# A change to a kernel

A Trainium2 kernel in raw Bass. Each change is traced through the code before it is run; then its result is given, and at the end why.

## The inputs

From the reference program:

~~~python
D_MODEL = 2048
BATCH = 1
SEQ = 256
DEPTH = 1
Q_BLOCK = 128
ROPE_THETA = 10000.0
NORM_EPS = 1e-6
MLA_HEADS = 8
MLA_NOPE_DIM = 128
MLA_ROPE_DIM = 64
MLA_V_DIM = 128
MLA_Q_LORA = 512
MLA_KV_LORA = 256
MLA_OUT = MLA_HEADS * MLA_V_DIM
DIFF_HEADS = 4
DIFF_HEAD_DIM = 128
DIFF_V_DIM = 2 * DIFF_HEAD_DIM
DIFF_W = DIFF_HEADS * 2 * DIFF_HEAD_DIM
DIFF_OUT = DIFF_HEADS * DIFF_V_DIM
MIX_WIDTH = MLA_OUT + DIFF_OUT
IN_SPLITS = (MLA_Q_LORA, MLA_KV_LORA, MLA_ROPE_DIM, DIFF_W, DIFF_W, DIFF_W)
IN_WIDTH = sum(IN_SPLITS)
MEM_TOKENS = 256
X_HEADS = 4
X_HEAD_DIM = 128
X_WIDTH = X_HEADS * X_HEAD_DIM
FFN_HIDDEN = int(math.ceil(8 * D_MODEL / 3 / 256) * 256)
PLE_DIM = 256
HEAD_DIM = 128
ATTN_HEADS = 8
RET_HEADS = 8
ATTN_WIDTH = ATTN_HEADS * HEAD_DIM
RET_WIDTH = RET_HEADS * HEAD_DIM
MIX_WIDTH_2 = ATTN_WIDTH + RET_WIDTH
IN_COLS = 3 * ATTN_WIDTH + 4 * RET_WIDTH
D_FF = -(-(8 * D_MODEL) // (3 * 256)) * 256
MOBA_BLOCK = 256
MOBA_TOPK = 3
MOBA_Q_CHUNK = 32
def setup_inputs(seed=0):
    out = dict(first_inputs(seed))
    for name, value in second_inputs(seed + 1).items():
        if name != "x":
            out[name + "_2"] = value
    return out
def setup_inputs(seed=0):
    import zlib
    import numpy as np
    out = dict(_drawn_inputs(seed))
    spreads = {}
    factors = {'g_q_lat': 8.0,
     'g_kv_lat': 8.0,
     'g_diff_sub': 3.783,
     'g_xattn': 8.0,
     'g_mem': 8.0,
     'g_ffn': 3.384,
     'q_norm_2': 8.0,
     'k_norm_2': 8.0,
     'g_ret_2': 2.997,
     'g_ple_2': 22.25,
     'b_ple_gate_2': 200.0}
    for name, (base, spread) in spreads.items():
        noise = np.random.default_rng([zlib.crc32(name.encode()), seed]).standard_normal(out[name].shape)
        drawn = base * np.exp(spread * noise) if base else spread * noise
        out[name] = __import__('jax').numpy.asarray(drawn.astype(out[name].dtype))
    for name, factor in factors.items():
        out[name] = (out[name] * factor).astype(out[name].dtype)
    return out
~~~

## The kernel

This version passes the check below. Parts that the changes do not touch are left out, as marked.

~~~python
from contextlib import ExitStack, contextmanager
import numpy as np
import concourse.bass as bass
from concourse import mybir
F32 = mybir.dt.float32
F32R = mybir.dt.float32r
I32 = mybir.dt.int32
ALU = mybir.AluOpType
ACT = mybir.ActivationFunctionType
AX = mybir.AxisListType
P = 128
T = 256
TT = T // P
D = 2048
KC = D // P
CB = 4
NB = CB * P
UK = 2
UE = UK * NB
RING = 4
MLA_H, NOPE, ROPE, Q_LAT, KV_LAT = 8, 128, 64, 512, 256
# ... lines 22 to 32 left out
BCOLS = CB * T
VECTORS = (("g_mix", KC), ("g_q_lat", Q_LAT // P), ("g_kv_lat", KV_LAT // P), ("g_xattn", KC), ("g_mem", KC),
# ... lines 35 to 37 left out
VCOL = {}
for _name, _n in VECTORS:
    VCOL[_name] = sum(n for m, n in VECTORS[:len(VCOL)])
VN = sum(n for _, n in VECTORS)
# ... lines 42 to 48 left out
C_IDENT, C_MASK, C_FREQ, C_N = 0, P, 2 * P, 2 * P + 4
U_IN = (Q_LAT + 512 + 3 * 1024) // NB * (KC // UK)
U_UQ = 3 * (Q_LAT // P // UK)
U_UKV = 4 * (KV_LAT // P // UK)
# ... lines 53 to 59 left out
AT_MEM = U_IN + U_UQ + U_UKV + RING
# ... lines 61 to 66 left out
        self.fixed, self.per, self.turn = 0, 0, None
# ... lines 68 to 97 left out
def two_blocks(nc: bass.Bass, stream, x_in, vectors, consts, tables, positions, out):
    with ExitStack() as ctx:
        def sb(name, shape, dt=F32):
            return ctx.enter_context(nc.sbuf_tensor(name, shape, dt))
        def sem(name):
            return ctx.enter_context(nc.semaphore(name))
        raw = sb("raw", [P, RING, UE])
        w_hi = sb("w_hi", [P, RING, UE], F32R)
        w_lo = sb("w_lo", [P, RING, UE], F32R)
        x = sb("x", [P, KC * T])
        norm_hi = sb("norm_hi", [P, KC * T], F32R)
        norm_lo = sb("norm_lo", [P, KC * T], F32R)
        mix_hi = sb("mix_hi", [P, KC * T], F32R)
        mix_lo = sb("mix_lo", [P, KC * T], F32R)
        heads = sb("heads", [P, 14 * BCOLS])
        tmp_a = sb("tmp_a", [P, BCOLS])
        tmp_b = sb("tmp_b", [P, BCOLS])
        tmp_c = sb("tmp_c", [P, BCOLS])
        tmp_d = sb("tmp_d", [P, BCOLS])
        tab = sb("tab", [P, 4 * T])
        vec = sb("vec", [P, VN + KC])
        con = sb("con", [P, C_N])
        ones = sb("ones", [P, P])
        r_main = sb("r_main", [P, T + TT])
        r_aux = heads[:, 54 * T:55 * T + TT]
        r_kv = tmp_d[:, 0:T + TT]
# ... lines 124 to 126 left out
        rowsum = sb("rowsum", [P, 3, 4])
        acc = ctx.enter_context(nc.psum_tensor("acc", [P, 2, BCOLS], F32))
        pt = ctx.enter_context(nc.psum_tensor("pt", [P, 2, 2 * T], F32))
        po = ctx.enter_context(nc.psum_tensor("po", [P, 2, 2 * T], F32))
# ... lines 131 to 137 stand in the diff
        raw_read = sem("raw_read")
        w_used = sem("w_used")
        block_taken = sem("block_taken")
        rows_ready = sem("rows_ready")
        squares_ready = sem("squares_ready")
        tile_squares = sem("tile_squares")
        sums_ready = sem("sums_ready")
        sums_done = sem("sums_done")
        ms_ready = sem("ms_ready")
        root_ready = sem("root_ready")
        inverse_ready = sem("inverse_ready")
        hi_ready = sem("hi_ready")
        kept_hi_ready = sem("kept_hi_ready")
        operand_ready = sem("operand_ready")
        swap_ready = sem("swap_ready")
        func_ready = sem("func_ready")
        heads_ready = sem("heads_ready")
        scores_done = sem("scores_done")
        nmax_ready = sem("nmax_ready")
        exp_ready = sem("exp_ready")
        probs_ready = sem("probs_ready")
        trans_done = sem("trans_done")
        probsT_ready = sem("probsT_ready")
        decayed_ready = sem("decayed_ready")
        head_done = sem("head_done")
        kept_ready = sem("kept_ready")
        head_split = sem("head_split")
        lam_ready = sem("lam_ready")
        out_ready = sem("out_ready")
        act_done = sem("act_done")
        dve_done = sem("dve_done")
        def chunks(t, first, n=CB):
            return t[:, first * T:(first + n) * T]
        def block_of(t, b):
            return t[:, bass.ds(b * BCOLS, BCOLS)]
        def by_chunk(ap):
            return ap.rearrange("p (c t) -> p c t", c=CB)
        def over_chunks(row):
            return row.rearrange("p (o t) -> p o t", o=1).broadcast_to([P, CB, T])
        def gain(name, c):
            return vec[:, bass.ds(c + VCOL[name], 1)]
        ident = con[:, C_IDENT:C_IDENT + P]
        mask = con[:, C_MASK:C_MASK + P]
        cos_w, sin_w = tab[:, 0:T], tab[:, T:2 * T]
        cos_n, sin_n = tab[:, 2 * T:3 * T], tab[:, 3 * T:4 * T]
        probs = (tmp_a, tmp_b, tmp_d)
        both_pt = pt[:, :, :].rearrange("p a b -> p (a b)")
        DQ, DK, DV, QN, QR, KN, MV, KR = 0, 8, 16, 24, 32, 36, 44, 52
# ... lines 186 to 188 left out
        NU = KC // UK
        NBD = D // NB
        ROTATED_FIRST, ROTATED_SECOND = 6, 8 + 2
        block = ctx.enter_context(nc.Block())
        @block.sync
        def _(sp):
# ... lines 195 to 203 stand in the diff
                    load(i * RING + (RING + s), s)
            for r in range(RAWS // RING * RING, RAWS):
                sp.wait_ge(raw_read, r - RING + 1)
                load(r, r % RING)
            for b in range(NBD):
                sp.wait_ge(out_ready, b + 1)
                sp.dma_start(block_of(out, b), block_of(x, b)).then_inc(out_stored, 16)
# ... lines 211 to 220 stand in the diff
        def _(pe):
            units, blocks, operands, seen, tiles, means, rotated, spreads = (Tally() for _ in range(8))
            job = [0]
            norm, mix = (norm_hi, norm_lo), (mix_hi, mix_lo)
            def unit_split():
                u = units.fixed - 1
                extra = (u >= AT_MEM) * N_MEM + (u >= AT_DECAY) * N_DECAY + (u >= AT_P) * N_P
                return units.value() + extra
            def one_block(n_units, act, k0=0, token_major=False, need=None, mid=None, mid_at=5):
                mids = mid if isinstance(mid, dict) else {mid_at: mid} if mid else {}
                act_hi, act_lo = act
                blocks.add()
                slot = (blocks.fixed - 1) % 2
                if blocks.fixed > 2:
                    pe.wait_ge(block_taken, blocks.value(2))
                for ki in range(n_units):
                    units.add()
                    s = (units.fixed - 1) % RING
                    pe.wait_ge(raw_read, unit_split())
                    if need:
                        pe.wait_ge(*need(ki))
                    for c in range(TT if token_major else CB):
                        for kk in range(UK):
                            k = k0 + ki * UK + kk
                            clear = ki == 0 and kk == 0 and (token_major or c % 2 == 0)
                            if token_major:
                                order = ((w_hi, act_hi), (w_lo, act_hi), (w_hi, act_lo))
                            else:
                                order = ((w_hi, act_hi), (w_hi, act_lo), (w_lo, act_hi))
                            for i, (w, a) in enumerate(order):
                                if token_major:
                                    last = pe.matmul(acc[:, slot, c * NB:(c + 1) * NB],
                                                     a[:, k * T + c * P:k * T + (c + 1) * P],
                                                     w[:, s, kk * NB:(kk + 1) * NB], start=clear and i == 0,
                                                     stop=ki == n_units - 1, skip_group_check=True)
                                else:
                                    last = pe.matmul(acc[:, slot, c * T:(c + 1) * T],
                                                     w[:, s, kk * NB + c * P:kk * NB + (c + 1) * P],
                                                     a[:, k * T:(k + 1) * T], start=clear and i == 0,
                                                     stop=ki == n_units - 1, skip_group_check=True)
                    last.then_inc(w_used, 1)
                    if ki in mids:
                        mids[ki]()
# ... lines 264 to 270 left out
            def means_read():
                if means.fixed:
                    pe.wait_ge(ms_ready, means.fixed)
# ... lines 274 to 289 left out
            def added_sums(both=False):
                return lambda: token_sums(tmp_c, CB, (sums_ready, seen.add(NBD)), both=both)
# ... lines 292 to 297 left out
            def head_sums(src, per=1):
                pe.wait_ge(tile_squares, tiles.add())
# ... lines 300 to 321 left out
            def operand_need(base):
                return lambda ki: (operand_ready, base + ki * UK // CB + 1)
# ... lines 324 to 388 left out
            def values(n):
# ... lines 390 to 396 left out
                prob_t = tmp_c[:, n % 2 * 2 * T:(n % 2 + 1) * 2 * T]
                first, width, wide = {"diff": (DV, 8 * P, 2), "mla": (MV, 8 * P, 1), "cross": (XV, 4 * P, 1),
# ... lines 399 to 408 left out
            def attend(n_jobs, at=None):
                n0 = job[0]
                pe.wait_ge(block_taken, blocks.fixed)
                if rotated.fixed:
                    pe.wait_ge(heads_ready, rotated.fixed)
                for i in range(n_jobs + 3):
                    if i < n_jobs:
                        scores(n0 + i)
                    if at and i in at:
                        at[i]()
                    if 2 <= i < n_jobs + 2:
# ... lines 420 to 429 stand in the diff
            one_block(NU, norm)
            one_block(NU, norm)
            one_block(NU, norm, token_major=True)
            one_block(NU, norm, token_major=True)
            operands.add(NBD + 2)
            for _ in range(3):
                one_block(Q_LAT // P // UK, mix, need=lambda ki: (operand_ready, NBD + 2))
            for i in range(4):
# ... lines 438 to 451 stand in the diff
            need = operand_need(operands.fixed)
            operands.add(NBD)
            mlp(need)
# ... lines 455 to 461 stand in the diff
            one_block(NU, norm, token_major=True)
            with turns(pe, 2, {units: 2 * NU, blocks: 2}):
                one_block(NU, norm)
                one_block(NU, norm)
            for b in range(4):
                one_block(NU, norm, token_major=b < 2)
# ... lines 468 to 470 left out
            operands.add(2)
            pe.wait_ge(operand_ready, operands.fixed)
            pe.wait_ge(head_split, nth(len(JOBS), SPLIT))
            residual(NU, mix, peel=True)
            need = operand_need(operands.fixed)
            operands.add(NBD)
            mlp(need)
            for _ in range(NBD):
                one_block(1, mix, need=lambda ki: (raw_read, AT_P + N_MEM + N_DECAY + N_P))
            residual(NU, norm, need=operand_need(operands.fixed), mid=added_sums())
            assert units.fixed == UNITS
        @block.scalar
        def _(act):
            raws, units, taken, rows, means, nmaxs = (Tally() for _ in range(6))
            job = [0]
            def take_raw():
                raws.add()
                at = raws.fixed - 1
                turn = at // RING + 1
                if raws.turn is not None:
                    turn = raws.turn * (raws.per // RING) + turn
                act.wait_ge(raw_landed[at % RING], turn * 16)
                return raw[:, at % RING, :]
            def split(n):
                for _ in range(n):
                    if units.turn is None and units.fixed == UNITS:
                        return
                    src = take_raw()
                    units.add()
                    if units.fixed > RING:
                        act.wait_ge(w_used, units.value(RING))
                    act.activation(w_hi[:, (units.fixed - 1) % RING, :], src, ACT.Copy).then_inc(w_hi_ready, 1)
# ... lines 503 to 508 stand in the diff
                act.wait_ge(rows_ready, rows.add())
            def hi_gained(src, dst, b, name, n=CB):
                for c in range(n):
                    last = act.activation(dst[:, bass.ds(b * BCOLS + c * T, T)], src[:, c * T:(c + 1) * T], ACT.Copy,
                                          scale=gain(name, b * CB + c))
                last.then_inc(hi_ready, 1)
            def squares(src):
                act.activation(tmp_a[:, :], src, ACT.Square).then_inc(squares_ready, 1)
            def swap(half):
                for a in range(0, P, 2 * half):
                    act.activation(tmp_b[a:a + half, :], tmp_a[a + half:a + 2 * half, :], ACT.Copy)
                    last = act.activation(tmp_b[a + half:a + 2 * half, :], tmp_a[a:a + half, :], ACT.Copy)
                last.then_inc(swap_ready, 1)
            def residual_block(b, name):
                wait_taken()
                squares(block_of(x, b))
                hi_gained(block_of(x, b), norm_hi, b, name)
            def residual(n_units, name, peel=0):
                for b in range(peel):
                    split(n_units)
                    residual_block(b, name)
                with turns(act, (NBD - peel) // 2, {units: 2 * n_units, raws: 2 * n_units, taken: 2}) as i:
                    for j in range(2):
                        split(n_units)
# ... lines 533 to 541 stand in the diff
                    taken.add()
                    wait_rows()
                    act.activation(block_of(mix_hi, i), tmp_b[:, :], ACT.Copy).then_inc(hi_ready, 1)
                for g, n in enumerate(GROUPS):
                    nd = n * CB // UK
# ... lines 547 to 551 left out
                    if g < len(GROUPS) - 1:
                        with turns(act, NBD // 2, {units: 2 * nd, raws: 2 * nd, taken: 2}):
# ... lines 554 to 557 left out
                    else:
                        for b in range(NBD):
                            split(nd)
                            wait_taken()
                            squares(block_of(x, b))
                            for c in range(CB):
                                last = act.activation(chunks(tmp_d, c, 1), chunks(x, b * CB + c, 1), ACT.Square,
                                                      scale=gain("g_final", b * CB + c))
                            last.then_inc(squares_ready, 1)
                            hi_gained(block_of(x, b), norm_hi, b, "g_both")
# ... lines 568 to 581 left out
            def copy_transposed(n):
# ... lines 583 to 588 left out
                dst = tmp_c[:, n % 2 * 2 * T:(n % 2 + 1) * 2 * T]
# ... lines 590 to 595 left out
            def keep(n):
# ... lines 597 to 602 left out
                else:
                    act.activation(chunks(mix_hi, h, 1), po[:, n % 2, 0:T], ACT.Copy).then_inc(hi_ready, 1)
# ... lines 605 to 616 left out
            def head_squares(src, dst, kept):
                act.wait_ge(kept_ready, kept)
                act.activation(dst, src, ACT.Square).then_inc(tile_squares, 1)
            def wait_scaled():
                act.wait_ge(ms_ready, means.add())
# ... lines 622 to 655 stand in the diff
                split(NU)
                wait_taken()
                swap(P // 2)
            split(2 * NU + 4)
# ... lines 660 to 665 left out
            attend(len(FIRST_JOBS), {
                6: lambda: head_squares(chunks(heads, DQ, 8), chunks(heads, DK, 8), DIFF_H),
                7: lambda: roots(r_head[:, :]),
                10: lambda: head_hi(8, chunks(heads, DQ, 8))})
            for m in range(N_MEM):
                src = take_raw()
# ... lines 672 to 693 stand in the diff
                split(2)
                roots(r_head[:, :])
                split(2)
                wait_scaled()
# ... lines 698 to 707 left out
            for b in range(2):
                split(NU)
                wait_taken()
                act.activation(tmp_b[:, :], tmp_a[:, :], ACT.Sigmoid).then_inc(func_ready, 1)
            raws.add(N_DECAY)
            ret_kept = DIFF_H + 4
            attend(len(SECOND_JOBS), {
                4: lambda: head_squares(chunks(heads, RQ), chunks(heads, RK), ret_kept),
                5: lambda: roots(r_head[:, :]),
                8: lambda: (means.add(), head_hi(8, chunks(heads, RQ), wait_rows),
                            head_squares(chunks(heads, RQ + 4), chunks(heads, RK + 4), ret_kept + 4)),
                9: lambda: roots(r_head[:, :]),
                12: lambda: (means.add(), head_hi(12, chunks(heads, RQ + 4), wait_rows))})
            residual(NU, "g_ffn_2")
            mlp("g_ple_2")
            src = take_raw()
            act.activation(mix_hi[:, 0:2 * T], src[:, 0:2 * T], ACT.Copy).then_inc(hi_ready, 1)
# ... lines 725 to 733 stand in the diff
                                          bias=gain("b_ple_gate_2", b * CB + c))
                last.then_inc(func_ready, 1)
            assert units.fixed == UNITS and raws.fixed == RAWS
        @block.vector
        def _(dve):
# ... lines 739 to 741 left out
            def link(ins):
                ins.then_inc(dve_done, 1)
                dve.wait_ge(dve_done, own.add())
            def next_raw():
                raws.add()
                return raw[:, (raws.fixed - 1) % RING, :]
            def split(n):
                for _ in range(n):
                    if units.turn is None and units.fixed == UNITS:
                        return
                    src = next_raw()
                    dve.wait_ge(w_hi_ready, units.add())
                    s = (units.fixed - 1) % RING
                    dve.tensor_tensor(w_lo[:, s, :], src, w_hi[:, s, :].bitcast(F32), ALU.subtract)\
                        .then_inc(raw_read, 1)
            def block_end(n_units):
                dve.wait_ge(w_used, ends.add(n_units))
                taken.add()
                return acc[:, (taken.fixed - 1) % 2, :]
# ... lines 761 to 763 left out
            def take_scaled(n_units, dst, r):
                src = block_end(n_units)
                took(dve.tensor_tensor(by_chunk(dst), by_chunk(src), over_chunks(r[:, 0:T]), ALU.mult))
            def take_token_major(n_units, first, width, b, r):
                src = block_end(n_units)
                for t in range(TT):
                    at = first * T + t * width + b * NB
                    last = dve.tensor_scalar(heads[:, at:at + NB], src[:, t * NB:(t + 1) * NB],
                                             r[:, T + t:T + t + 1], None, ALU.mult)
                took(last)
            def take_added(n_units, b):
                src = block_end(n_units)
                took(dve.tensor_tensor(block_of(x, b), block_of(x, b), src, ALU.add))
            def root_ready_of(r):
                dve.wait_ge(root_ready, roots_n.add())
                link(dve.reciprocal(r, r))
            def mean_squares(r, src, count, eps):
                dve.wait_ge(sums_done, sums.add())
                dve.tensor_scalar(r, src, 1.0 / count, eps, ALU.mult, ALU.add).then_inc(ms_ready, 1)
                means.add()
            def head_mean_squares(count, eps):
                mean_squares(r_head[:, :], pt[:, 0, 0:4 * TT], count, eps)
            def head_inverses(factor=None):
                dve.wait_ge(root_ready, roots_n.add())
                ins = dve.reciprocal(r_head[:, :], r_head[:, :])
                if factor is not None:
                    link(ins)
                    ins = dve.tensor_scalar(r_head[:, :], r_head[:, :], factor, None, ALU.mult)
                ins.then_inc(inverse_ready, 1)
            def scaled(ins):
                ins.then_inc(ms_ready, 1)
                dve.wait_ge(ms_ready, means.add())
            def token_norm(r, count, both=False):
# ... lines 797 to 802 stand in the diff
                    dve.wait_ge(sums_ready, added.value())
                dve.tensor_tensor(dst[:, :], dst[:, :], src[:, :], ALU.add).then_inc(sums_ready, 1)
                added.add()
# ... lines 806 to 808 left out
            def low_gained(src, dst, b, name, n=CB, first=0, done=operand_ready):
                dve.wait_ge(hi_ready, his.add())
                dst_hi, dst_lo = dst
                for c in range(n):
                    at = bass.ds(b * BCOLS + (first + c) * T, T)
                    last = dve.scalar_tensor_tensor(out=dst_lo[:, at], in0=src[:, c * T:(c + 1) * T],
                                                    scalar=gain(name, b * CB + c), in1=dst_hi[:, at].bitcast(F32),
                                                    op0=ALU.mult, op1=ALU.subtract)
                last.then_inc(done, 1)
            def rotate(dst, cos, sin):
                dve.wait_ge(swap_ready, swaps.add())
                dve.tensor_tensor(by_chunk(dst), by_chunk(tmp_a[:, :]), over_chunks(cos), ALU.mult)
                link(dve.tensor_tensor(by_chunk(tmp_b[:, :]), by_chunk(tmp_b[:, :]), over_chunks(sin), ALU.mult))
                dve.tensor_tensor(dst, dst, tmp_b[:, :], ALU.add).then_inc(heads_ready, 1)
            def clear_sums(*which):
                for t in which:
                    link(dve.memset(t[:, :], 0.0))
            def residual_block(n_units, b, name):
                take_added(n_units, b)
                add_squares()
                low_gained(block_of(x, b), (norm_hi, norm_lo), b, name)
            def residual(n_units, name):
                clear_sums(tmp_c)
                with turns(dve, NBD // 2, {units: 2 * n_units, raws: 2 * n_units, ends: 2 * n_units, taken: 2,
                                           squared: 2, added: 2, his: 2}) as i:
                    for j in range(2):
                        split(n_units)
# ... lines 836 to 844 stand in the diff
                    link(dve.tensor_tensor(tmp_a[:, :], tmp_a[:, :], tmp_b[:, :], ALU.mult))
                    take_scaled(NU, tmp_b[:, :], r_main)
                    dve.tensor_tensor(tmp_b[:, :], tmp_b[:, :], tmp_a[:, :], ALU.mult).then_inc(rows_ready, 1)
                    dve.wait_ge(rows_ready, rows.add())
                    low(block_of(mix_lo, i), tmp_b[:, :], block_of(mix_hi, i))
                for g, n in enumerate(GROUPS):
                    nd = n * CB // UK
# ... lines 852 to 857 left out
                    if g < len(GROUPS) - 1:
                        with turns(dve, NBD // 2, {units: 2 * nd, raws: 2 * nd, ends: 2 * nd, taken: 2}) as i:
# ... lines 860 to 864 left out
                    else:
                        clear_sums(tmp_c, tmp_b)
                        with turns(dve, NBD // 2, {units: 2 * nd, raws: 2 * nd, ends: 2 * nd, taken: 2, squared: 4,
                                                   added: 4, his: 2}) as i:
                            for j in range(2):
# ... lines 870 to 872 left out
                                add_squares()
                                add_squares(tmp_d, tmp_b)
                                low_gained(block_of(x, b), (norm_hi, norm_lo), b, "g_both")
            def maxima(n):
# ... lines 877 to 879 left out
                if kind == "ret":
                    if h % 2 == 0:
                        src = next_raw()
                        at = raws.fixed - 1
                        dve.wait_ge(raw_landed[at % RING], 16 * (at // RING + 1))
# ... lines 885 to 892 left out
                    if h == R_H - 1:
                        dve.wait_ge(decayed_ready, R_H)
                        dve.sem_inc(raw_read, N_DECAY)
# ... lines 896 to 908 left out
                dve.tensor_scalar(m, m, -SCALE[kind], None, ALU.mult).then_inc(nmax_ready, 1)
# ... lines 910 to 934 left out
            def split_head(n):
                kind, h = JOBS[n]
                if kind in SPLIT:
                    low(chunks(mix_lo, h, 1), po[:, n % 2, 0:T], chunks(mix_hi, h, 1), head_split)
# ... lines 939 to 950 left out
            def diff_scale():
                dve.wait_ge(sums_done, sums.add())
                for e in range(2):
                    o = chunks(heads, DQ, 8).rearrange("p (h e t) -> p e h t", h=DIFF_H, e=2)[:, e]
                    last = dve.scalar_tensor_tensor(out=o, in0=o, scalar=gain("g_diff_sub", e), in1=by_chunk(both_pt),
                                                    op0=ALU.mult, op1=ALU.mult)
                scaled(last)
            def ret_scale(half):
                o, g = chunks(heads, RQ + 4 * half), chunks(heads, RG + 4 * half)
                dve.wait_ge(sums_done, sums.add())
                for c in range(4):
                    last = dve.scalar_tensor_tensor(out=chunks(o, c, 1), in0=chunks(o, c, 1),
                                                    scalar=gain("g_ret_2", 4 * half + c), in1=chunks(both_pt, c, 1),
                                                    op0=ALU.mult, op1=ALU.mult)
                scaled(last)
                dve.tensor_tensor(o, o, g, ALU.mult).then_inc(rows_ready, 1)
                dve.wait_ge(rows_ready, rows.add())
            def kept_low(first, src):
                n = src.shape[1] // T
                dve.wait_ge(kept_hi_ready, kept_his.add())
                dve.tensor_tensor(chunks(mix_lo, first, n), src, chunks(mix_hi, first, n).bitcast(F32), ALU.subtract)\
                    .then_inc(operand_ready, 1)
            dve.memset(ones[:, :], 1.0)
# ... lines 974 to 992 stand in the diff
                last = dve.tensor_scalar(chunks(angle, i, 1), pos, con[:, C_FREQ + i // 2:C_FREQ + i // 2 + 1], None,
                                         ALU.mult)
            link(last)
            dve.wait_ge(func_ready, funcs.add())
# ... lines 997 to 1027 stand in the diff
            for half in range(2):
                rows_ = slice(half * P // 2, (half + 1) * P // 2)
# ... lines 1030 to 1037 stand in the diff
                split(NU)
                take_scaled(NU, tmp_a[:, :], r_main)
# ... lines 1040 to 1046 stand in the diff
            split(2)
            take_scaled(2, tmp_a[:, :], r_aux)
            rotate(chunks(heads, QR), cos_n, sin_n)
            for b in range(2):
                split(1)
                take_scaled(1, chunks(heads, KN + b * CB), r_kv)
            for b in range(2):
                split(1)
                take_token_major(1, MV, 8 * P, b, r_kv)
# ... lines 1056 to 1060 left out
            clear_sums(tmp_c)
            for m in range(N_MEM):
                dve.engine_nop().then_inc(rows_ready, 1)
                rows.add()
# ... lines 1065 to 1083 stand in the diff
            means.add()
            link(dve.tensor_tensor(r_kv[:, :], r_aux[:, :], r_aux[:, :], ALU.mult))
# ... lines 1086 to 1093 stand in the diff
                split(2)
                head_mean_squares(P, EPS)
                split(1)
                head_inverses()
                split(1)
                dve.wait_ge(sums_done, sums.add())
                scaled(dve.scalar_tensor_tensor(out=tmp_a[:, :], in0=tmp_a[:, :],
                                                scalar=gain("q_norm_2" if b < 2 else "k_norm_2", 0), in1=both_pt,
                                                op0=ALU.mult, op1=ALU.mult))
                split(2)
                rotate(chunks(heads, AQ + b * CB), cos_w, sin_w)
                split(2)
                if b < 3:
                    take_scaled(NU, tmp_a[:, :], r_main)
            for b in range(2):
                take_token_major(NU, AV, 8 * P, b, r_main)
                for c in range(KC // 2 * b, KC // 2 * (b + 1)):
                    xs = chunks(x, c, 1)
                    dve.scalar_tensor_tensor(out=xs, in0=xs, scalar=gain("g_final", c), in1=r_aux[:, 0:T],
                                             op0=ALU.mult, op1=ALU.mult)
                if b == 0:
                    split(NU)
            with turns(dve, 2, {units: 2 * NU, raws: 2 * NU, ends: 2 * NU, taken: 2, swaps: 2, own: 2}) as i:
                for j in range(2):
                    split(NU)
                    take_scaled(NU, tmp_a[:, :], r_main)
                    rotate(block_of(heads, i * 2 + (RQ // CB + j)), cos_n, sin_n)
            for b in range(2):
                split(NU)
                take_token_major(NU, RV, 8 * P, b, r_main)
            for b in range(2):
                split(NU)
                take_scaled(NU, tmp_a[:, :], r_main)
                dve.wait_ge(func_ready, funcs.add())
                dve.tensor_tensor(chunks(heads, RG + b * CB), tmp_a[:, :], tmp_b[:, :], ALU.mult)\
# ... lines 1129 to 1138 left out
            mlp("g_ple_2")
            src = next_raw()
            low(mix_lo[:, 0:2 * T], src[:, 0:2 * T], mix_hi[:, 0:2 * T], raw_read)
            for b in range(NBD):
# ... lines 1143 to 1151 stand in the diff
                dve.tensor_tensor(block_of(x, b), block_of(x, b), tmp_b[:, :], ALU.add).then_inc(out_ready, 1)
            assert units.fixed == UNITS and raws.fixed == RAWS
def weight_units(w, columns=None):
    if columns is not None:
        w = w[:, columns]
    k, n = w.shape
    return w.reshape(k // P // UK, UK, P, n // NB, NB).transpose(3, 0, 2, 1, 4).reshape(-1, P, UE)
# ... lines 1159 to 1177 left out
def stream_of(a):
    rope0 = Q_LAT + KV_LAT
# ... lines 1180 to 1203 left out
def constants():
    con = np.zeros((P, C_N), np.float32)
# ... lines 1206 to 1238 left out
~~~

## The check

Each version is built for the chip and then run in the instruction-level simulator with its race detector on. The run must end, and the outputs must be finite and agree with the reference within bounds. A version can fail by a data race, a semaphore race, a deadlock, NaN or inf, wrong values, a read of memory that it has not written, or a refusal by the build. The simulator fills memory that was never written with NaN and refuses most reads of bytes that still belong to an earlier tile.

## Change 1, to the kernel above

~~~diff
--- before.py
+++ after.py
@@ -131,7 +131,7 @@
         raw_landed = [sem(f"raw_landed{i}") for i in range(RING)]
         x_landed = [sem(f"x_landed{i}") for i in range(D // NB)]
         vec_landed = sem("vec_landed")
-        pos_landed = sem("pos_landed")
+        con_landed = sem("con_landed")
         tab_landed = sem("tab_landed")
         out_stored = sem("out_stored")
         w_hi_ready = sem("w_hi_ready")
@@ -195,9 +195,14 @@
             def load(r, slot):
                 sp.dma_start(raw[:, slot, :], stream[bass.ds(r, 1)].rearrange("o p n -> (o p) n"))\
                     .then_inc(raw_landed[slot], 16)
+            def load_x(b):
+                sp.dma_start(block_of(x, b), block_of(x_in, b)).then_inc(x_landed[b], 16)
+            sp.dma_start(vec[:, 0:VN], vectors).then_inc(vec_landed, 16)
             for b in range(NBD):
-                sp.dma_start(block_of(x, b), block_of(x_in, b)).then_inc(x_landed[b], 16)
-                load(b, b)
+                load_x(b)
+                if b < RING // 2:
+                    load(2 * b, 2 * b)
+                    load(2 * b + 1, 2 * b + 1)
             with sp.Fori(0, RAWS // RING - 1) as i:
                 for s in range(RING):
                     sp.wait_ge(raw_read, i * RING + (s + 1))
@@ -211,10 +216,9 @@
             sp.wait_ge(out_stored, 16 * NBD)
         @block.gpsimd
         def _(pool):
-            pool.dma_start(vec[:, 0:VN], vectors).then_inc(vec_landed, 16)
-            pool.dma_start(con[:, :], consts).then_inc(vec_landed, 16)
+            pool.dma_start(con[:, :], consts).then_inc(con_landed, 16)
             pool.dma_start(tmp_b[:, 0:T].bitcast(I32), positions.rearrange("(o t) -> o t", o=1).broadcast_to([P, T]))\
-                .then_inc(pos_landed, 16)
+                .then_inc(con_landed, 16)
             pool.wait_ge(heads_ready, ROTATED_FIRST)
             pool.dma_start(tab[:, :], tables).then_inc(tab_landed, 16)
         @block.tensor
@@ -420,10 +424,9 @@
                         transposes(n0 + i - 2)
                     for n in outputs_at(n0, n_jobs, i):
                         values(n)
-            pe.wait_ge(vec_landed, 32)
             pe.wait_ge(lam_ready, 1)
             pe.matmul(po[:, 1, 0:2], ones[:, :], lam[:, 0:2], start=True, stop=True).then_inc(sums_done, 1)
-            one_block(NU, norm, need=operand_need(0), mid=added_sums(True), mid_at=6)
+            one_block(NU, norm, need=operand_need(0), mid=added_sums(True))
             one_block(NU, norm, mid=tile_sums(Q_LAT // P))
             one_block(NU, norm, mid=tile_sums(KV_LAT // P, True))
             one_block(NU, norm)
@@ -438,14 +441,13 @@
                 one_block(1, mix, k0=CB, token_major=i >= 2)
             rotated.add(ROTATED_FIRST)
             attend(len(FIRST_JOBS), {7: lambda: head_sums(chunks(heads, DK, 8), 2), 9: spread})
-            one_block(NU, norm, need=lambda ki: (raw_read, AT_MEM + ki * UK // CB + 1), mid=added_sums(True),
-                      mid_at=6)
+            one_block(NU, norm, need=lambda ki: (raw_read, AT_MEM + ki * UK // CB + 1), mid=added_sums(True))
             one_block(NU, norm, token_major=True)
             operands.add(1)
             pe.wait_ge(operand_ready, operands.fixed)
             pe.wait_ge(head_split, MLA_H)
             residual(NU, mix)
-            one_block(NU, norm, need=operand_need(operands.fixed), mid=added_sums(), mid_at=6)
+            one_block(NU, norm, need=operand_need(operands.fixed), mid=added_sums())
             operands.add(NBD)
             attend(len(CROSS_JOBS))
             residual(CB // UK, mix, need=lambda ki: (head_split, MLA_H + UK * (ki + 1)))
@@ -455,7 +457,7 @@
             def both_sums():
                 token_sums(tmp_c, CB, (sums_ready, seen.add(2 * NBD)), both=True)
                 token_sums(tmp_b, CB, bank=1, both=True)
-            one_block(NU, norm, need=operand_need(operands.fixed), mid=both_sums, mid_at=6)
+            one_block(NU, norm, need=operand_need(operands.fixed), mid=both_sums, mid_at=3)
             operands.add(NBD)
             for b in range(1, 5):
                 one_block(NU, norm, token_major=b == 4, mid={1: lambda: head_sums(tmp_b), 3: spread})
@@ -503,6 +505,10 @@
             def roots(r):
                 act.wait_ge(ms_ready, means.add())
                 act.activation(r, r, ACT.Sqrt).then_inc(root_ready, 1)
+            def split_with_root(r):
+                split(NU - 2)
+                roots(r)
+                split(2)
             def wait_taken(n=1):
                 act.wait_ge(block_taken, taken.add(n))
             def wait_rows():
@@ -533,9 +539,10 @@
                         residual_block(i * 2 + (j + peel), name)
             def mlp(last_gain):
                 def pair(i, first=False):
-                    split(NU)
                     if first:
-                        roots(r_main[:, 0:T])
+                        split_with_root(r_main[:, 0:T])
+                    else:
+                        split(NU)
                     wait_taken()
                     act.activation(tmp_b[:, :], tmp_a[:, :], ACT.Sigmoid).then_inc(func_ready, 1)
                     split(NU)
@@ -622,34 +629,43 @@
             def head_hi(first, src, wait=wait_scaled):
                 wait()
                 act.activation(chunks(mix_hi, first, src.shape[1] // T), src, ACT.Copy).then_inc(kept_hi_ready, 1)
-            act.wait_ge(vec_landed, 32)
-            for b in range(NBD):
+            act.wait_ge(vec_landed, 16)
+            def start_hi(b):
                 act.wait_ge(x_landed[b], 16)
                 hi_gained(block_of(x, b), norm_hi, b, "g_mix")
-                split(1)
+            def start_squares(b):
                 if b:
                     act.wait_ge(sums_ready, b)
                 squares(block_of(x, b))
+            for b in range(2):
+                start_hi(b)
+                split(2)
+            for b in range(NBD):
+                if b < 2:
+                    start_hi(b + 2)
+                start_squares(b)
+                split(1)
             wait_rows()
             act.activation(lam[:, 2:4], lam[:, 2:4], ACT.Exp).then_inc(func_ready, 1)
+            split(2)
+            roots(r_main[:, :])
+            split(2)
+            wait_taken()
+            act.activation(tmp_c[:, :], tmp_a[:, :], ACT.Square).then_inc(tile_squares, 1)
+            hi_gained(tmp_a, mix_hi, 0, "g_q_lat")
             split(4)
             wait_rows()
             act.activation(tab[:, :], tab[:, :], ACT.Sin).then_inc(func_ready, 1)
-            split(NU - 4)
-            roots(r_main[:, :])
-            wait_taken()
-            act.activation(tmp_c[:, :], tmp_a[:, :], ACT.Square).then_inc(tile_squares, 1)
-            hi_gained(tmp_a, mix_hi, 0, "g_q_lat")
-            split(NU)
+            split(2)
             roots(r_aux[:, 0:T])
+            split(2)
             wait_taken()
             act.activation(tmp_c[:, 0:2 * T], tmp_a[:, 0:2 * T], ACT.Square).then_inc(tile_squares, 1)
             for c in range(KV_LAT // P):
                 last = act.activation(chunks(mix_hi, CB + c, 1), chunks(tmp_a, c, 1), ACT.Copy,
                                       scale=gain("g_kv_lat", c))
             last.then_inc(hi_ready, 1)
-            split(NU)
-            roots(r_kv[:, :])
+            split_with_root(r_kv[:, :])
             wait_taken()
             swap(P // 2)
             for _ in range(3):
@@ -672,22 +688,22 @@
                 wait_rows()
                 squares(src)
                 hi_gained(src, norm_hi, m, "g_mem")
-            split(NU)
-            roots(r_aux[:, :])
+            split_with_root(r_aux[:, :])
             taken.add(2)
             split(NU)
             residual(NU, "g_xattn")
-            split(NU)
-            roots(r_main[:, 0:T])
+            split_with_root(r_main[:, 0:T])
             taken.add()
             attend(len(CROSS_JOBS))
             residual(CB // UK, "g_ffn")
             mlp(None)
-            split(NU)
+            split(4)
             roots(r_aux[:, :])
+            split(2)
             means.add()
             wait_rows()
             act.activation(r_main[:, :], r_main[:, :], ACT.Sqrt).then_inc(root_ready, 1)
+            split(2)
             for b in range(4):
                 wait_taken()
                 act.activation(tmp_b[:, :], tmp_a[:, :], ACT.Square).then_inc(tile_squares, 1)
@@ -725,9 +741,10 @@
             split(NBD)
             taken.add(NBD)
             for b in range(NBD):
-                split(NU)
                 if b == 0:
-                    roots(r_main[:, 0:T])
+                    split_with_root(r_main[:, 0:T])
+                else:
+                    split(NU)
                 wait_taken()
                 for c in range(CB):
                     last = act.activation(chunks(tmp_b, c, 1), chunks(tmp_a, c, 1), ACT.Sigmoid,
@@ -797,6 +814,10 @@
                 w = T + TT if both else T
                 mean_squares(r[:, 0:w], po[:, 0, 0:w], count, EPS)
                 root_ready_of(r[:, 0:w])
+            def split_with_norm(r, count, both=False):
+                split(NU - 2)
+                token_norm(r, count, both)
+                split(2)
             def add_squares(src=tmp_a, dst=tmp_c):
                 dve.wait_ge(squares_ready, squared.add())
                 if added.fixed:
@@ -836,9 +857,10 @@
                         residual_block(n_units, i * 2 + j, name)
             def mlp(last_gain):
                 def pair(i, first=False):
-                    split(NU)
                     if first:
-                        token_norm(r_main, D)
+                        split_with_norm(r_main, D)
+                    else:
+                        split(NU)
                     take_scaled(NU, tmp_a[:, :], r_main)
                     split(NU)
                     dve.wait_ge(func_ready, funcs.add())
@@ -974,19 +996,23 @@
             dve.memset(chunks(heads, KR, 1)[P // 2:P, :], 0.0)
             dve.memset(chunks(heads, KR + 1, 1)[0:P // 2, :], 0.0)
             clear_sums(tmp_c)
-            dve.wait_ge(vec_landed, 32)
+            dve.wait_ge(vec_landed, 16)
             dve.tensor_tensor(lam[:, 0:2], vec[:, VCOL["lambda_q1"]:VCOL["lambda_q1"] + 2],
                               vec[:, VCOL["lambda_k1"]:VCOL["lambda_k1"] + 2], ALU.mult).then_inc(lam_ready, 1)
-            link(dve.tensor_tensor(vec[:, VCOL["g_both"]:VCOL["g_both"] + KC], vec[:, VCOL["g_final"]:VCOL["g_final"] + KC],
-                                   vec[:, VCOL["g_mix_2"]:VCOL["g_mix_2"] + KC], ALU.mult))
+            dve.tensor_tensor(vec[:, VCOL["g_both"]:VCOL["g_both"] + KC], vec[:, VCOL["g_final"]:VCOL["g_final"] + KC],
+                              vec[:, VCOL["g_mix_2"]:VCOL["g_mix_2"] + KC], ALU.mult)
+            for b in range(2):
+                low_gained(block_of(x, b), (norm_hi, norm_lo), b, "g_mix")
+                split(2)
             for b in range(NBD):
-                low_gained(block_of(x, b), (norm_hi, norm_lo), b, "g_mix")
+                if b < 2:
+                    low_gained(block_of(x, b + 2), (norm_hi, norm_lo), b + 2, "g_mix")
+                add_squares()
                 split(1)
-                add_squares()
             dve.wait_ge(sums_done, sums.add())
             dve.tensor_copy(lam[:, 2:4], po[:, 1, 0:2]).then_inc(rows_ready, 1)
             dve.wait_ge(rows_ready, rows.add())
-            dve.wait_ge(pos_landed, 16)
+            dve.wait_ge(con_landed, 32)
             pos, angle, turn_n = heads[:, 0:T], heads[:, BCOLS:2 * BCOLS], heads[:, 2 * BCOLS:3 * BCOLS]
             link(dve.tensor_copy(pos, tmp_b[:, 0:T].bitcast(I32)))
             for i in range(4):
@@ -997,31 +1023,33 @@
             link(dve.tensor_tensor(lam[:, 0:1], lam[:, 3:4], lam[:, 2:3], ALU.subtract))
             link(dve.tensor_scalar(lam[:, 0:1], lam[:, 0:1], -LAMBDA_INIT, None, ALU.add))
             split(2)
+            token_norm(r_main, D, True)
+            split(2)
+            take_scaled(NU, tmp_a[:, :], r_main)
+            low_gained(tmp_a, (mix_hi, mix_lo), 0, "g_q_lat")
             for i in range(4):
                 last = dve.tensor_scalar(chunks(turn_n, i, 1), chunks(angle, i, 1), 1.0 / (2 * np.pi),
                                          0.25 if i % 2 == 0 else 0.0, ALU.mult, ALU.add)
             link(last)
             link(dve.tensor_scalar(turn_n, turn_n, ROUNDER, None, ALU.add))
+            split(1)
             link(dve.tensor_scalar(turn_n, turn_n, -ROUNDER, None, ALU.add))
             for part in TWO_PI_PARTS:
+                split(1)
                 link(dve.scalar_tensor_tensor(out=angle, in0=turn_n, scalar=-part, in1=angle, op0=ALU.mult,
                                               op1=ALU.add))
-            split(2)
             for i in (0, 2):
                 last = dve.tensor_scalar(chunks(angle, i, 1), chunks(angle, i, 1), float(np.pi / 2), None, ALU.add)
             link(last)
             dve.tensor_scalar(tab[:, :], angle, PI_IN, -PI_IN, ALU.min, ALU.max).then_inc(rows_ready, 1)
             rows.add()
-            split(NU - 4)
-            token_norm(r_main, D, True)
+            split(2)
+            token_norm(r_aux, Q_LAT)
+            split(2)
             dve.wait_ge(func_ready, funcs.add())
             for i, s in enumerate((sin_w, sin_n)):
                 last = dve.tensor_scalar(s, s, con[:, C_FREQ + 2 + i:C_FREQ + 3 + i], None, ALU.mult)
             link(last)
-            take_scaled(NU, tmp_a[:, :], r_main)
-            low_gained(tmp_a, (mix_hi, mix_lo), 0, "g_q_lat")
-            split(NU)
-            token_norm(r_aux, Q_LAT)
             take_scaled(NU, tmp_a[:, :], r_main)
             low_gained(tmp_a, (mix_hi, mix_lo), 0, "g_kv_lat", n=KV_LAT // P, first=CB)
             link(dve.tensor_tensor(chunks(tmp_a, 2, 2), chunks(tmp_a, 2, 2), chunks(tab, 2, 2), ALU.mult))
@@ -1030,8 +1058,7 @@
                 last = dve.tensor_tensor(chunks(heads, KR + half, 1)[rows_, :], chunks(tmp_a, 2, 1)[rows_, :],
                                          chunks(tmp_a, 3, 1)[rows_, :], ALU.add)
             last.then_inc(heads_ready, 1)
-            split(NU)
-            token_norm(r_kv, KV_LAT, True)
+            split_with_norm(r_kv, KV_LAT, True)
             take_scaled(NU, tmp_a[:, :], r_main)
             rotate(chunks(heads, DQ), cos_w, sin_w)
             for b in range(1, 4):
@@ -1040,7 +1067,7 @@
                 rotate(chunks(heads, DQ + b * CB), cos_w, sin_w)
             for b in range(2):
                 split(NU)
-                take_token_major(NU, DV, 8 * P, b, r_main)
+            take_token_major(NU, DV, 8 * P, b, r_main)
             for b in range(2):
                 split(2)
                 take_scaled(2, chunks(heads, QN + b * CB), r_aux)
@@ -1065,19 +1092,17 @@
                 src = next_raw()
                 add_squares()
                 low_gained(src, (norm_hi, norm_lo), m, "g_mem", done=raw_read)
-            split(NU)
-            token_norm(r_aux, D, True)
+            split_with_norm(r_aux, D, True)
             take_scaled(NU, chunks(heads, XK), r_aux)
             split(NU)
             take_token_major(NU, XV, 4 * P, 0, r_aux)
             residual(NU, "g_xattn")
-            split(NU)
-            token_norm(r_main, D)
+            split_with_norm(r_main, D)
             take_scaled(NU, chunks(heads, XQ), r_main)
             attend(len(CROSS_JOBS))
             residual(CB // UK, "g_ffn")
             mlp(None)
-            split(NU)
+            split(4)
             token_norm(r_aux, D, True)
             dve.wait_ge(sums_done, sums.add())
             dve.tensor_scalar(r_main[:, :], po[:, 1, 0:T + TT], 1.0 / D, None, ALU.mult).then_inc(ms_ready, 1)
@@ -1086,8 +1111,10 @@
             link(dve.tensor_tensor(r_main[:, :], r_main[:, :], r_kv[:, :], ALU.mult))
             dve.tensor_scalar(r_main[:, :], r_main[:, :], EPS, None, ALU.add).then_inc(rows_ready, 1)
             dve.wait_ge(rows_ready, rows.add())
+            split(2)
             root_ready_of(r_main[:, :])
             link(dve.tensor_tensor(r_main[:, :], r_main[:, :], r_aux[:, :], ALU.mult))
+            split(2)
             take_scaled(NU, tmp_a[:, :], r_main)
             dve.wait_ge(tab_landed, 16)
             for b in range(4):
@@ -1143,9 +1170,10 @@
                 split(1)
                 took(dve.tensor_copy(block_of(heads, b), block_end(1)))
             for b in range(NBD):
-                split(NU)
                 if b == 0:
-                    token_norm(r_main, D)
+                    split_with_norm(r_main, D)
+                else:
+                    split(NU)
                 take_scaled(NU, tmp_a[:, :], r_main)
                 dve.wait_ge(func_ready, funcs.add())
                 link(dve.tensor_tensor(tmp_b[:, :], tmp_b[:, :], block_of(heads, b), ALU.mult))
~~~

### Trace

1. Hunks in order.
- Semaphores: `pos_landed` becomes `con_landed`.
- SP: `vec` loads first on SP; x loads interleave with two raw loads each for b=0,1 (raw slots 0..3).
- Pool: `con` and positions both increment `con_landed`.
- PE: the wait on `vec_landed` goes; `mid_at` 6 becomes the default 5 in three blocks, and 3 for `both_sums`.
- ACT: `split_with_root`; the start is reordered into `start_hi`/`start_squares`; the root, q_lat, Sin and r_aux pieces move; the splits around later roots change.
- DVE: `split_with_norm`; the start is reordered to match; `g_both` loses its `link`; the angle code moves after the first take; splits change around norms; in the DV loop `take_token_major` moves out one indent.

2. Loads. Slots 0..3 each get one load before the Fori, as before, and x block b still goes to `x_landed[b]`. `vec_landed` now gets 16 from one DMA, and ACT and DVE wait 16. `con_landed` gets 16 twice, and DVE waits 32, the full sum. By the Trainium skill's page on DMA, only the full count says that all data landed; 32 is reachable only with both complete. `con[:, C_FREQ...]` and `tmp_b` are read after that wait. Closed. The lam matmul reads `ones` and `lam`, not `vec`, so PE loses nothing there.

3. Start counts. NU = 16/2 = 8, RING = 4. ACT splits 2+2 then 1×4, making 8; then 2, root, 2, making 12 at the first take. The old count was 4+4+4 = 12. Then 4+2+2 reaches 20, as before. DVE splits 4+4 = 8, 2, norm, 2 = 12; then 1, one per part of `TWO_PI_PARTS`, 2, 2. With three parts that is 20; the length is in a left-out line.

4. Does hi/low order match? ACT's `hi_ready` order is blocks 0,1,2,3; DVE's `low_gained` order is 0,1,2,3. `start_squares(b)` waits `sums_ready` b, which DVE's `add_squares` gives before its next wait on `squares_ready`. PE's `operand_need(0)` asks for 1 at ki=0,1, 2 at ki=2,3, up to 4. Closed.

5. Can the first norm hang? DVE splits 10 units before `token_norm`. Unit 10 needs w_hi 10, and ACT needs `w_used` 6. PE gives 6 at ki=5, then runs the mid sums. `sums_ready` 4 is already given. DVE's `sums_done` arrives, ACT's root follows its own tenth split. Closed. For r_aux: both engines have split 18, needing `w_used` 14, that is ki=5 of block 2, where `tile_sums` sits and `tile_squares` is already posted. Closed on the printed lines, with three parts.

6. `both_sums` at ki=3: four units ahead plus `split(4)` is unit 8 of the block, needing `w_used` 4 of it, which is ki=3's increment before the mid. Closed. The other `split_with_*` pairs stop at 4+6 = 10 ahead, needing unit 6, that is ki=5. Closed.

7. `g_both` without `link`: the next DVE reader of that range is `low_gained(... "g_both")` in the later mlp, and ACT's reader is there too, far downstream of many semaphore exchanges that follow later DVE instructions. Closed for practical purposes.

8. DV loop. New code:
`for b in range(2): split(NU)` then, outside, `take_token_major(NU, DV, 8 * P, b, r_main)` with b = 1.
PE still runs two token-major blocks there. Numbering PE's blocks: q_lat 1, kv_lat 2, then DQ blocks 3 to 6, DV blocks 7 and 8, the three uq blocks 9 to 11, four ukv blocks 12 to 15. Does one take suffice for two blocks? Each take calls `block_end`, which does `ends.add(n_units)`, `taken.add()` and picks slot `(taken.fixed - 1) % 2`.

9. Values by hand. After DQ: `taken` = 6, `ends` = 48. Block 7 writes slot 0 after `block_taken` 5 and ends at `w_used` 56; block 8 writes slot 1 after `block_taken` 6 and ends at 64. The lone take has `ends` 56, `taken` 7, slot 0: it reads block 7 and stores it in block 1's columns. This read is ordered, and block 9 on slot 0 waits `blocks.value(2)` = 7. So the wrong columns get written, but no race yet; columns b=0 of DV are left without their write.

10. Next take: `split(2)`, then `take_scaled(2, chunks(heads, QN))` with `ends` = 58, `taken` = 8, slot 1. Slot 1 is where PE accumulates block 8, whose units are 57..64. The wait `w_used >= 58` covers only its first two units. Is there another ordering? `split` waits `w_hi_ready`, and ACT gave that after a `w_used` four lower. Units 63 and 64 also write both banks of slot 1, and the take's own wait does not cover them. `raw_read` for 63 and 64 was already given, so PE needs nothing from DVE's take to write them. The same bank and quadrant, accessed by TensorE and VectorE at once, is a collision by the Trainium skill's PSUM page.

11. The following take repeats it: `ends` = 60, `taken` = 9, slot 0, which holds block 9 (units 65, 66). The take's own wait does not cover them. The shift of one block persists.

12. Later consequence: `attend` in PE begins with `pe.wait_ge(block_taken, blocks.fixed)`, that is 15. DVE's takes before its own attention are 6+1+3+4 = 14. PE would stop there, as DVE's later takes come after attention. The run would therefore also hang if it got that far. It comes after steps 10 and 11.

13. The remaining DVE hunks (XK, XQ, `r_aux` before the root product, last NBD loop) keep their split totals: 6+2, or 4+2+2, each 8. Nothing earlier than step 10 is found in them.

14. Weighing: the dedented take makes every later take one block early. The first thing met is the read of acc slot 1, whose own wait does not cover PE's matmuls of units 63 and 64, then that of slot 0 with 65 and 66. The deadlock at PE's `block_taken` 15 and the unwritten DV half come later in the run. The forecast is a data race on the accumulator banks.

Verdict before the run: it fails with a data race (chance of passing: 2 in 100).

### Result

The version deadlocked.

~~~text
DeadlockException: Deadlock detected!
simulate(): machine quiescent with 14 timeline(s) still parked — deadlock:
  Core 0: ACT waits for DVE, DVE waits for ACT.
  The program has branches, so an instruction said to be still to come may never run.
  Core 0: ACT is stuck at I-13796 (Activation, kernel.py:525): block_taken (Sem115) is 10 and must be >= 11. DVE I-17272 (TensorTensor, kernel.py:783) would add 1, but comes 4 instructions after I-17265, where DVE is stuck; 60 more instructions would add to it.
  Core 0: DVE i
~~~

## Trying a fix

Steps 8 and 9 found it: the dedented `take_token_major(NU, DV, ...)` drops one take. `block_taken` is therefore 10 after the QR take, while ACT's `wait_taken()` before its swap needs 11; DVE likely waits for `swap_ready` in that rotate. Both takes belong in the loop.

~~~diff
--- before.py
+++ after.py
@@ -1068,5 +1068,5 @@
             for b in range(2):
                 split(NU)
-            take_token_major(NU, DV, 8 * P, b, r_main)
+                take_token_major(NU, DV, 8 * P, b, r_main)
             for b in range(2):
                 split(2)
~~~

With both DV takes inside the loop, DVE has 6+2+3 = 11 takes at the QR rotate and 15 before attention, so ACT's 11 and PE's 15 are reached, and each take again reads its own finished block. The remaining risk is a second fault in the moved splits, the unlinked `g_both`, or a `TWO_PI_PARTS` that does not have three parts. The printed counts agree with three, so a pass is likely. Chance of passing: 92 in 100.

The patched version passed the check.

The run confirms the one-line patch under the simulator; the patched version was not run on a chip. It cures the fault: each DV block has its take again, and with it that take's waits for `w_used` and `block_taken`. It gives up nothing the change set out to do, since the dedent served none of its moves. That ACT swaps at QR rests on left-out lines. The pass fits three `TWO_PI_PARTS` and the unlinked `g_both`, though no run tested either alone.

## Why change 1 failed

The rule comes from the code: a wait for a count hangs when the increment it lacks can come only from later in the queue of an engine that is itself waiting for the waiter. Before the change, each of the two passes over the DV columns held both `split(NU)` and its take, so `block_taken` kept pace with PE's blocks. A chip would hang too, because engines run their own streams and meet only through semaphores.

The trace in hindsight. Steps 8 and 9 hold, but step 14 ranked the effects wrongly. It put the accumulator race first and the hang "later in the run". Steps 10 and 11 looked at the takes' own waits, but `split` reaches units 70 and 72 before them, which orders `w_used` 66 and 68, so units 63 and 64, and 65 and 66, are ordered before DVE's reads; the run reported no race before the hang. In the patched version the two DV takes and first QN take wait for `ends` 56, 64 and 66.

Step 12 named a real shortfall, 14 against 15 at PE's `attend`, but assumed that PE meets the missing count first. No step counted ACT's own waits on `block_taken`. The printed `rotate` waits for `swap_ready`, and ACT's printed pattern is `wait_taken()` then `swap(P // 2)`. So `rotate(chunks(heads, QR), cos_n, sin_n)` likely needs an ACT swap behind such a wait, though those ACT lines are left out. Counting takes there would have pointed to a hang before KN.

To carry over. When an edit moves a consuming call out of a loop, recount its semaphore on every engine that waits on it and find the first wait that the lower count can never meet. That hang is certain on every schedule; an access left unordered is a separate fault.
